# A change to a kernel

A Trainium2 kernel in raw Bass. Each change is traced through the code before it is run; then its result is given, and at the end why.

## The inputs

From the reference program:

~~~python
D_MODEL = 1024
BATCH = 1
SEQ = 512
DEPTH = 1
MIX_WIDTH = D_MODEL
N_BRANCH = 3
CONV_A_K = 3
CONF_K = 31
CHUNK = 128
SGU_HEADS = 8
SGU_HEAD_DIM = MIX_WIDTH // SGU_HEADS
D_FF = 4 * D_MODEL
EPS = 1e-6
IN_COLS = 3 * MIX_WIDTH + 2 * MIX_WIDTH + 2 * MIX_WIDTH + N_BRANCH * D_MODEL
SPLITS = tuple(int(s) for s in np.cumsum([MIX_WIDTH] * 7 + [D_MODEL] * 2))
kernel_name = "hybrid_conv_sgu_gated_block"
_drawn_inputs = setup_inputs
def setup_inputs(seed: int = 0) -> dict:
    key = jax.random.key(seed)
    ks = jax.random.split(key, 24)
    n = jax.random.normal
    f32 = jnp.float32
    def gain(k, shape):
        return 1.0 + 0.05 * n(k, shape, f32)
    return {
        "x": n(ks[0], (BATCH, SEQ, D_MODEL), f32),
        "norm_mix_pre": gain(ks[1], (DEPTH, D_MODEL)),
        "norm_mix_post": gain(ks[2], (DEPTH, D_MODEL)),
        "norm_ffn_pre": gain(ks[3], (DEPTH, D_MODEL)),
        "norm_ffn_post": gain(ks[4], (DEPTH, D_MODEL)),
        "w_in": n(ks[5], (DEPTH, D_MODEL, IN_COLS), f32) * D_MODEL ** -0.5,
        "conv_a_w": n(ks[6], (DEPTH, CONV_A_K, MIX_WIDTH), f32) * CONV_A_K ** -0.5,
        "conf_dw_w": n(ks[7], (DEPTH, CONF_K, MIX_WIDTH), f32) * CONF_K ** -0.5,
        "conf_dw_b": 0.02 * n(ks[8], (DEPTH, MIX_WIDTH), f32),
        "conf_ln_g": gain(ks[9], (DEPTH, MIX_WIDTH)),
        "conf_ln_b": 0.02 * n(ks[10], (DEPTH, MIX_WIDTH), f32),
        "sgu_ln_g": gain(ks[11], (DEPTH, MIX_WIDTH)),
        "sgu_ln_b": 0.02 * n(ks[12], (DEPTH, MIX_WIDTH), f32),
        "sgu_ws": n(ks[13], (DEPTH, SGU_HEADS, CHUNK, CHUNK), f32) * CHUNK ** -0.5,
        "sgu_b": 1.0 + 0.1 * n(ks[14], (DEPTH, SGU_HEADS, CHUNK), f32),
        "w_branch": n(ks[15], (DEPTH, N_BRANCH, MIX_WIDTH, D_MODEL), f32) * MIX_WIDTH ** -0.5,
        "w_out": n(ks[16], (DEPTH, D_MODEL, D_MODEL), f32) * D_MODEL ** -0.5,
        "w_ff1": n(ks[17], (DEPTH, D_MODEL, D_FF), f32) * D_MODEL ** -0.5,
        "w_ff2": n(ks[18], (DEPTH, D_FF, D_MODEL), f32) * D_FF ** -0.5,
    }
def setup_inputs(seed=0):
    import zlib
    import numpy as np
    out = dict(_drawn_inputs(seed))
    spreads = {}
    factors = {'conf_dw_b': 4.471,
     'conf_ln_g': 2.931,
     'conf_ln_b': 8.0,
     'sgu_ln_g': 4.687,
     'sgu_ln_b': 8.0}
    for name, (base, spread) in spreads.items():
        noise = np.random.default_rng([zlib.crc32(name.encode()), seed]).standard_normal(out[name].shape)
        drawn = base * np.exp(spread * noise) if base else spread * noise
        out[name] = __import__('jax').numpy.asarray(drawn.astype(out[name].dtype))
    for name, factor in factors.items():
        out[name] = (out[name] * factor).astype(out[name].dtype)
    return out
~~~

## The kernel

This version passes the check below. Parts that the changes do not touch are left out, as marked.

~~~python
from contextlib import ExitStack
import concourse.bass as bass
from concourse import mybir
F32 = mybir.dt.float32
F32R = mybir.dt.float32r
ALU = mybir.AluOpType
ACT = mybir.ActivationFunctionType
P = 128
D = 1024
SEQ = 512
KT = D // P
CH = SEQ // P
HALF = D // 2
CONV_A = 3
CONF_K = 31
PAD = CONF_K - 1
QUARTERS = 4
EPS = 1e-6
ROOT_D = 32
assert ROOT_D ** 2 == D
RING = 4
RAW = 2
WARM = 10
X_LOADS = ((0,), (1,), (2, 3), (4, 5), (6, 7))
SUMSQ_BEFORE = {0: (0, 1), 1: (2, 3)}
NORMED_BEHIND = {4: (0, 1, 2, 3), 5: (4, 5, 6, 7)}
COL_A = 0
COL_CONF = COL_A + CONV_A
COL_CONF_B = COL_CONF + CONF_K
COL_LN_G = COL_CONF_B + 1
COL_LN_B = COL_LN_G + 1
COL_SGU_G = COL_LN_B + 1
COL_SGU_B = COL_SGU_G + 1
COLS = COL_SGU_B + 1
ROW_MIX_POST, ROW_FFN_PRE, ROW_FFN_POST = range(3)
U_V = 0
U_MIX = U_V + 2 * CH
PER_TILE = 6
U_GATE = U_MIX + PER_TILE * KT
U_OUT = U_GATE + 3 * 2 * KT
U_FF = U_OUT + KT
HALF_T = SEQ // 2
UP, DOWN = 0, 1
ORDER = ((1, 2, 5, 3, 6, 7, 4), (5, 1, 2, 3, 6, 7, 4))
PER_BLOCK = 2 * len(ORDER[UP])
PER_QUARTER = 2 * PER_BLOCK
UNITS = U_FF + QUARTERS * PER_QUARTER
BLOCK_UNITS = KT
SET_OF = {1: "11", 2: "12", 4: "22", 5: "22-21", 3: "21+12-11-22", 6: "21-22-11", 7: "11-21"}
X_DONE = {"11": 4, "12": 4, "22": 7, "22-21": 8, "21+12-11-22": 9, "21-22-11": 10, "11-21": 11}
H_ORDER = ("22", "22-21", "11", "12", "21+12-11-22", "21-22-11", "11-21")
H_SLOT = {"22": 4, "22-21": 0, "11-21": 0, "11": 1, "21-22-11": 1, "12": 2, "21+12-11-22": 3}
LOADED = {1: (0, 0), 2: (1, 0), 3: (1, 1), 5: (0, 0)}
ADDED = {5: (0, 1), 6: (1, 1), 4: (1, 0), 7: (0, 1)}
SLOTS = 10
def slot_of(f, product):
    return {1: 0, 2: 2, 3: 6, 7: 6}.get(product, 8 if f == DOWN else 4)
def ff_unit(q, f, product, h):
    return U_FF + q * PER_QUARTER + f * PER_BLOCK + 2 * ORDER[f].index(product) + h
def piece_of(u):
    q, n = divmod(u - U_FF, PER_QUARTER)
    f, n = divmod(n, PER_BLOCK)
    return q, f, ORDER[f][n // 2], n % 2
def stands_alone(u):
    return piece_of(u)[:3] == (QUARTERS - 1, DOWN, 7)
def is_loaded(u):
    return piece_of(u)[2] in LOADED or stands_alone(u)
def by_dma(u):
    return piece_of(u)[2] in (5, 6, 4) or stands_alone(u)
def ff_slot(u):
    _, f, product, h = piece_of(u)
    return (4 if stands_alone(u) else slot_of(f, product)) + h
def earlier_in_slot(u):
    return [v for v in range(U_FF, u) if ff_slot(v) == ff_slot(u)]
def ff_loads(u):
    many = sum(is_loaded(v) for v in earlier_in_slot(u))
    return 16 * (U_FF // RAW + 2 * many + 1 if ff_slot(u) < RAW else many + 1)
def side_loads(q, f):
    return 16 * (U_FF // RAW + 2 * (2 * q + f) + 2)
def sums_beside(q, f, h):
    return 2 * (2 * q + f) + h + 1
def sums_in_slot(u):
    return 16 * (sum(by_dma(v) for v in earlier_in_slot(u)) + 1)
def source(u, added=False):
    q, f, product, h = piece_of(u)
    k_half, n_half = (ADDED if added else LOADED)[3 if not added and stands_alone(u) else product]
    if f == DOWN:
        k_half = 1 - k_half
    at = 2 * (2 * k_half + n_half) if f == UP else CH * n_half + 2 * k_half
    return U_FF + (2 * q + f) * BLOCK_UNITS + at + h
def up_bank(q, product):
    return 4 if product == 2 else 2 * (q % 2) if product in (1, 6, 7, 4) else 2 - 2 * (q % 2)
def down_bank(q, product):
    return 6 if product == 2 else up_bank(q, product)
ON_TOP_OF = {6: 1, 7: 6, 4: 7, 3: 5}
ADDS = {1: (1, 0, 1), 2: (1, 0, 1), 5: (0, 1, -1), 3: (1, 1, -1), 6: (1, 1, -1), 7: (0, 1, -1), 4: (0, 0, 1)}
FIRST_SUMS = tuple((0, product) for product in (5, 1, 3, 4))
def is_read(q, product):
    return product != 2 or q == QUARTERS - 1
def sums_after(q, product, t):
    earlier = sum(2 * is_read(p, n) for p in range(q) for n in ORDER[DOWN])
    for n in ORDER[DOWN]:
        if n == product:
            return earlier + t + 1
        earlier += 2 * is_read(q, n)
SOURCE = {"22": "22", "11": "11", "12": "12", "22-21": "22", "11-21": "21", "21-22-11": "11",
          "21+12-11-22": "12"}
FINAL = (2, 3, 0, 1)
SQUARES = ((2, 0), (3, 0), (2, 1), (3, 1), (0, 1), (1, 1), (0, 0), (1, 0))
LAST_PRODUCT = {(1, 0): 2, (1, 1): 6, (0, 1): 7, (0, 0): 4}
TAPS_OWN = (4, 4, 3, 4)
TAPS_NEXT = (3, 3)
N_OWN, N_NEXT = sum(TAPS_OWN), sum(TAPS_NEXT)
N_LATE = CONF_K - 1 - N_OWN - N_NEXT
BLOCKS = ((0, 0), (1, 0), (2, 0), (0, 1), (1, 1), (2, 1), (3, 0), (3, 1))
BLOCK_PIECES = ([(n, piece) for n in range(2) for piece in range(CH - 1)] +
                [(n, CH - 1) for n in range(2)] +
                [(n, piece) for n in range(2, len(BLOCKS)) for piece in range(CH)])
class Count:
    def __init__(self, first, i=None, per=0):
        self.first, self.i, self.per = first, i, per
    def plus(self, n):
        return Count(self.first + n, self.i, self.per)
    def times(self, n, more=0):
        here = n * self.first + more
        return here if self.i is None else self.i * (n * self.per) + here
    @property
    def ring(self):
        return self.first % RING
    @property
    def raw(self):
        return self.first % RAW
    def loads(self):
        here = 16 * (self.first // RAW + 1)
        return here if self.i is None else self.i * (16 * self.per // RAW) + here
def build(nc, x_d, xt_d, gain_d, units_d, cols_d, rows_d, ws_d, bs_d, out_d):
    kept_d = nc.dram_tensor("mixed_kept", (SEQ, D), F32, kind="Internal").ap()
    with ExitStack() as ctx:
        place = {}
        def sb(name, shape, dt=F32):
            place[name] = -(-nc.sbuf_base // 32) * 32
            return ctx.enter_context(nc.sbuf_tensor(name, shape, dt))
        def over(name, shape, first, skip=0, dt=F32):
            return nc.alloc_sbuf_tensor_at(name, shape, dt, offset=place[first] + 4 * skip)
        def sem(name):
            return ctx.enter_context(nc.semaphore(name))
        raw = sb("raw", [P, RAW, D])
        w_hi = sb("w_hi", [P, RING, D], F32R)
# ... lines 149 to 153 left out
        c_hi = sb("c_hi", [P, KT, SEQ], F32R)
        c_lo = sb("c_lo", [P, KT, SEQ], F32R)
# ... lines 156 to 177 left out
        row_rstd = y_s
        cols = sb("cols", [P, KT, COLS])
        ident = sb("ident", [P, P])
# ... lines 181 to 188 left out
        rstd = sb("rstd", [P, 4 * CH])
        power = sb("power", [P, CH])
        gain = sb("gain", [P, KT])
        ps = ctx.enter_context(nc.psum_tensor("ps", [P, 8, 512], F32))
# ... lines 193 to 196 left out
        def set_over(name, first, skip=0, many=4):
            return over(name, [P, many, CH, HALF_T], first, skip * D, dt=F32R)
# ... lines 199 to 210 left out
        def plain(name, first, skip=0):
            return over(name, [P, CH, HALF_T], first, skip * D)
# ... lines 213 to 225 left out
        x_again = sem("x_again")
        gain_loaded = sem("gain_loaded")
        table_ready = sem("table_ready")
        xt_loaded = [sem(f"xt_loaded{n}") for n in range(len(X_LOADS))]
        half_loaded = sem("half_loaded")
        half_hi = sem("half_hi")
        half_lo = sem("half_lo")
        gained_hi = sem("gained_hi")
        gained_lo = sem("gained_lo")
        rstd_spread = sem("rstd_spread")
        row_rstd_ready = sem("row_rstd_ready")
        xn_ready = sem("xn_ready")
        rows_again = sem("rows_again")
        cols_loaded = sem("cols_loaded")
        spatial_loaded = [sem(f"spatial_loaded{n}") for n in range(2)]
        w_hi_ready = sem("w_hi_ready")
        w_lo_ready = sem("w_lo_ready")
        unit_done = sem("unit_done")
        consts_ready = sem("consts_ready")
        cols_scaled = sem("cols_scaled")
        sumsq_ready = sem("sumsq_ready")
        meansq_step = sem("meansq_step")
        rstd_ready = sem("rstd_ready")
# ... lines 249 to 315 left out
        def block_whole(engine, c, half, before, first_unit):
            if c < CH - 1:
                engine.wait_ge(block_done, before + BLOCKS.index((c, half)) + 1)
            else:
                engine.wait_ge(unit_done, first_unit + CH * (half + 1))
# ... lines 321 to 323 left out
            def load(unit, slot):
                sp.dma_start(raw[:, slot, :], units_d[unit]).then_inc(raw_loaded[slot], 16)
            def x_load(c):
                sp.dma_start(resid[:, c, :], x_d[c * P:(c + 1) * P, :]).then_inc(x_loaded[c], 16)
            def xt_load(n):
                ks = X_LOADS[n]
                sp.dma_start(xt[:, ks[0]:ks[-1] + 1, :], xt_d[ks[0]:ks[-1] + 1].rearrange("k p t -> p k t")
                             ).then_inc(xt_loaded[n], 16)
# ... lines 332 to 371 left out
            def side_load(q, f):
                for h in range(2):
                    sp.wait_ge(w_lo_ready, ff_unit(q, f, 1, h) + 1)
                    sp.dma_start(slots[h], units_d[source(ff_unit(q, f, 7, h), added=True)]
                                 ).then_inc(raw_loaded[h], 16)
# ... lines 377 to 385 left out
            def behind_sums(q, f, product):
                u = ff_unit(q, f, product, 1)
                sp.wait_ge(raw_added[ff_slot(u)], sums_in_slot(u))
# ... lines 389 to 423 left out
        def _(pool):
            nc.gpsimd.memset(power[:, :], -0.5).then_inc(consts_ready, 1)
            nc.gpsimd.memset(ident[:, :], 0.0).then_inc(consts_ready, 1)
            nc.gpsimd.memset(mean_of[:, :], 1.0 / D).then_inc(consts_ready, 1)
            nc.gpsimd.memset(ones[:, :].bitcast(F32), 1.0).then_inc(consts_ready, 1)
            pool.wait_ge(consts_ready, 4)
            nc.gpsimd.affine_select(out=ident[:, :], in_=ident[:, :], compare_op=ALU.not_equal,
                                    fill=1.0, base=0, pattern=[[-1, P]],
                                    channel_multiplier=1).then_inc(consts_ready, 1)
            steps = 0
            def inverse_rms(n, column, second=None):
                nonlocal steps
                pool.wait_ge(sumsq_ready, max(column, second or 0) + 1)
                other = 0.0 if second is None else sumsq[:, second:second + 1]
                nc.gpsimd.tensor_scalar(meansq[:, n:n + 1], sumsq[:, column:column + 1], other, EPS,
                                        ALU.add, ALU.add).then_inc(meansq_step, 1)
                steps += 1
                pool.wait_ge(meansq_step, steps)
                nc.gpsimd.tensor_tensor(rstd[:, n:n + 1], meansq[:, n:n + 1], power[:, 0:1],
                                        ALU.pow).then_inc(rstd_ready, 1)
            for c in range(CH):
                inverse_rms(c, c)
            def load_spatial(j, slot):
                pool.dma_start(ws_raw[:, slot, :], ws_d[j]).then_inc(spatial_loaded[slot], 16)
                pool.dma_start(bs_row[:, slot, :],
                               bs_d[j:j + 1, :].to_broadcast([P, P])).then_inc(spatial_loaded[slot], 16)
            def mask_spatial(slot, loads):
                pool.wait_ge(spatial_loaded[slot], loads)
                nc.gpsimd.affine_select(out=ws_raw[:, slot, :], in_=ws_raw[:, slot, :],
                                        compare_op=ALU.is_ge, fill=0.0, base=0, pattern=[[1, P]],
                                        channel_multiplier=-1).then_inc(ws_masked, 1)
            for j in range(2):
                load_spatial(j, j)
            pool.wait_ge(bn_ready, 3 * CH)
            nc.gpsimd.tensor_scalar(v_rstd[:, 0, :], mv[:, :, 1], 1.0, EPS, ALU.mult,
                                    ALU.add).then_inc(v_rstd_ready, 1)
            pool.wait_ge(v_rstd_ready, 1)
            nc.gpsimd.tensor_tensor(v_rstd[:, 1, :], v_rstd[:, 0, :], power[:, :],
                                    ALU.pow).then_inc(v_rstd_ready, 1)
            for j in range(KT):
                if j >= 2:
                    pool.wait_ge(s_step, 3 * (j - 1))
                    load_spatial(j, j % 2)
                mask_spatial(j % 2, 32 * (j // 2 + 1))
            for j in range(KT):
                pool.wait_ge(conf_tap, KT * (N_OWN + N_NEXT) + N_LATE * (j + 1))
                if j == 0:
                    pool.wait_ge(s_step, 3 * KT)
                    nc.gpsimd.tensor_copy(u_act[:, :], conf[:, j, :]).then_inc(chan_sum, 1)
                else:
                    pool.wait_ge(chan_sum, j)
                    nc.gpsimd.tensor_tensor(u_act[:, :], u_act[:, :], conf[:, j, :],
                                            ALU.add).then_inc(chan_sum, 1)
            for j in range(1, KT):
                pool.wait_ge(squared, j + 1)
                if j > 1:
                    pool.wait_ge(sq_sum, j - 1)
                nc.gpsimd.tensor_tensor(nrm[:, 0, :], nrm[:, 0, :], nrm[:, j, :],
                                        ALU.add).then_inc(sq_sum, 1)
            def add_block(q, f, product, halves=(0, 1)):
                for h in halves:
                    u = ff_unit(q, f, product, h)
                    slot = ff_slot(u)
                    if is_loaded(u):
                        pool.wait_ge(raw_loaded[slot], ff_loads(u))
                    else:
                        pool.wait_ge(w_lo_ready, earlier_in_slot(u)[-1] + 1)
                    pool.dma_start(slots[slot], units_d[source(u, added=True)],
                                   accum_op=ALU.add).then_inc(raw_added[slot], 16)
# ... lines 493 to 520 left out
        def _(act):
            def copy_hi(dst, src, scale=1.0):
                return nc.scalar.activation(dst, src, ACT.Copy, scale=scale)
            def split_hi(u, into=None, free=True):
                act.wait_ge(raw_loaded[u.raw], u.loads())
                if free and u.first >= RING:
                    act.wait_ge(unit_done, u.times(1, 1 - RING))
                copy_hi(w_hi[:, u.ring, :] if into is None else into,
                        raw[:, u.raw, :]).then_inc(w_hi_ready, 1)
            def ff_hi(u, into=None, free=True):
                slot = ff_slot(u)
                q, f, product, h = piece_of(u)
                if by_dma(u):
                    act.wait_ge(raw_added[slot], sums_in_slot(u))
                elif product == 7:
                    act.wait_ge(summed, sums_beside(q, f, h))
                else:
                    act.wait_ge(raw_loaded[slot], ff_loads(u))
                if free:
                    act.wait_ge(unit_done, u + 1 - RING)
                copy_hi(w_hi[:, u % RING, :] if into is None else into, slots[slot]).then_inc(w_hi_ready, 1)
            def after(u):
                act.wait_ge(unit_done, u.times(1, 1))
            def sum_squares(n, src, dump):
                nc.scalar.activation(dump, src, ACT.Square, scale=1 / ROOT_D,
                                     accum_out=sumsq[:, n:n + 1]).then_inc(sumsq_ready, 1)
            act.dma_start(xt[:, 0, :], xt_d[0]).then_inc(xt_loaded[0], 16)
            act.dma_start(gain[:, :], gain_d).then_inc(gain_loaded, 16)
            act.dma_start(xt[:, 1, :], xt_d[1]).then_inc(xt_loaded[1], 16)
            act.wait_ge(consts_ready, 1)
            nc.scalar.activation(sumsq[:, 0:CH], power[:, :], ACT.Copy).then_inc(table_ready, 1)
            def gain_hi(n):
                act.wait_ge(xt_loaded[n], 16)
                for k in X_LOADS[n]:
                    nc.scalar.activation(c_hi[:, k, :], xt[:, k, :], ACT.Copy,
                                         scale=gain[:, k:k + 1]).then_inc(gained_hi, 1)
            act.wait_ge(half_loaded, 16)
            copy_hi(w_hi[:, 0, 0:HALF], raw[:, 0, 0:HALF]).then_inc(half_hi, 1)
            act.wait_ge(gain_loaded, 16)
            gain_hi(0)
            act.wait_ge(raw_loaded[0], 16)
            copy_hi(w_hi[:, 0, HALF:], raw[:, 0, HALF:]).then_inc(w_hi_ready, 1)
            gain_hi(1)
            for n in range(1, CH):
                gain_hi(n + 1)
                split_hi(Count(n))
            def xn_hi(ks):
                for k in ks:
                    act.wait_ge(xn_ready, k + 1)
                    copy_hi(a_hi[:, k, :], xt[:, k, :]).then_inc(act_hi_ready, 1)
            for n in range(2 * CH):
                u = Count(U_V + n)
                after(u)
                for c in SUMSQ_BEFORE.get(n, ()):
                    act.wait_ge(x_loaded[c], 16)
                    if c == 0:
                        act.wait_ge(table_ready, 1)
                    if c >= 2:
                        act.wait_ge(sumsq_ready, c - 1)
                    sum_squares(c, resid[:, c, :].rearrange("p (b n) -> p b n", b=2),
                                ps[:, CH + 2 * (c % 2):CH + 2 * (c % 2) + 2, :])
                split_hi(u.plus(RING))
                if n == CH - 2:
                    act.wait_ge(rstd_spread, 1)
                    nc.scalar.activation(row_rstd[:, :], ps[:, 2 * CH - 1, :], ACT.Copy).then_inc(row_rstd_ready, 1)
                xn_hi(NORMED_BEHIND.get(n, ()))
                if n % CH == CH - 1:
                    half = n // CH
                    for c in range(CH):
                        act.wait_ge(rstd_ready, c + 1)
                        nc.scalar.activation(by_token[:, c, half * HALF:(half + 1) * HALF],
                                             ps[:, half * CH + c, :], ACT.Gelu_apprx_tanh,
                                             scale=rstd[:, c:c + 1]).then_inc(v_ready, 1)
            def mix_tile(u, j, b):
                tile = j.times(1)
# ... lines 596 to 601 left out
                split_hi(u.plus(1 + RING))
                act.wait_ge(cols_scaled, 1)
                act.wait_ge(glu_ready, j.times(1, 1))
                nc.scalar.activation(conf[:, tile, :], glu[:, tile, 0:SEQ], ACT.Identity,
# ... lines 606 to 611 left out
                nc.scalar.activation(v_tile[:, :, :], by_token[:, :, bass.ds(j.times(P), P)],
                                     ACT.Copy).then_inc(v_tile_ready, 1)
                after(u.plus(2))
                if j.first:
                    act.wait_ge(prod_ready, j.times(1))
                nc.scalar.activation(h_copy, ps[:, 2, :], ACT.Copy).then_inc(h_copied, 1)
                split_hi(u.plus(2 + RING))
                after(u.plus(3))
# ... lines 620 to 642 left out
            def gate(u, n, b):
                after(u)
                if n.first >= 2:
                    act.wait_ge(gated, n.times(1, -1))
                nc.scalar.activation(duo[:, b, :], ps[:, 2 * b, :], ACT.Tanh,
                                     scale=0.5).then_inc(gate_ready, 1)
                split_hi(u.plus(RING))
            def behind_branch(u):
                after(u.plus(1))
                split_hi(u.plus(1 + RING))
# ... lines 653 to 697 left out
            def first_ff(units):
                for n in units:
                    act.wait_ge(unit_done, U_OUT + n + 1)
                    ff_hi(U_FF + n, free=False)
            def part(c):
                return slice(c % 2 * P, (c % 2 + 1) * P)
# ... lines 704 to 724 left out
            def x_difference_hi(name, done):
                act.wait_ge(x_diff, done)
                copy_hi(xs_hi[name], x_of[name][:, :, :]).then_inc(x_hi_ready, 1)
# ... lines 728 to 743 left out
            def done(q, f, product, h):
                act.wait_ge(unit_done, ff_unit(q, f, product, h) + 1)
            def split_behind(q, f, product, h):
                u = ff_unit(q, f, product, h) + RING
                if u < UNITS:
                    ff_hi(u)
            def keep(q, product, name, h=None):
                bank = up_bank(q, product)
                if h is None:
                    dst, src = h_of[name][:, :, :], ps[:, bank:bank + 2, :]
                    src = src.rearrange("p b (e t) -> p (b e) t", e=2)
                else:
                    dst = h_of[name][:, 2 * h:2 * h + 2, :]
                    src = ps[:, bank + h, :].rearrange("p (e t) -> p e t", e=2)
                nc.scalar.activation(dst, src, ACT.Copy).then_inc(kept, 1)
            def rectify(q, n, name, sign):
                h = h_of[name][:, :, :]
                nc.scalar.activation(h, h, ACT.Relu, scale=sign).then_inc(rectified, 1)
                act.wait_ge(rectified, 4 * q + n)
                nc.scalar.activation(h, h, ACT.Square).then_inc(hidden, 1)
            def set_hi(q, name):
                copy_hi(hs_hi[name], h_of[SOURCE[name]][:, :, :]).then_inc(set_hi_ready, 1)
            for q in range(QUARTERS):
# ... lines 767 to 832 left out
                for product in ORDER[DOWN]:
# ... lines 834 to 843 left out
                    for n, (c, half) in enumerate(SQUARES):
# ... lines 845 to 847 left out
                        if n >= 2:
                            act.wait_ge(sumsq_ready, 4 * CH + n - 1)
                        sum_squares(4 * CH + n, by_token[:, c, half * HALF:(half + 1) * HALF],
                                    ps[:, 4 + n % 2, :])
                        if (c, 1 - half) in SQUARES[:n]:
                            last = 3 * CH + FINAL.index(c)
                            act.wait_ge(sumsq_ready, 4 * CH + n + 1)
                            act.wait_ge(meansq_step, last + 1)
                            nc.scalar.activation(rstd[:, last:last + 1], sumsq[:, 4 * CH + n:4 * CH + n + 1],
                                                 ACT.Sqrt, bias=meansq[:, last:last + 1]).then_inc(end_root, 1)
        @block.vector
        def _(dve):
            def lo(dst, src, hi, scale=None):
                if scale is None:
                    return nc.vector.tensor_tensor(dst, src, hi, ALU.subtract)
                return nc.vector.scalar_tensor_tensor(out=dst, in0=src, scalar=scale, in1=hi,
                                                      op0=ALU.mult, op1=ALU.subtract)
            def split_lo(u, into=None, hi=None):
                dve.wait_ge(w_hi_ready, u.times(1, 1))
                lo(w_lo[:, u.ring, :] if into is None else into, raw[:, u.raw, :],
                   w_hi[:, u.ring, :] if hi is None else hi).then_inc(w_lo_ready, 1)
            def ff_lo(u, into=None, hi=None):
                dve.wait_ge(w_hi_ready, u + 1)
                lo(w_lo[:, u % RING, :] if into is None else into, slots[ff_slot(u)],
                   w_hi[:, u % RING, :] if hi is None else hi).then_inc(w_lo_ready, 1)
            def after(u):
                dve.wait_ge(unit_done, u.times(1, 1))
            def gain_lo(n):
                for k in X_LOADS[n]:
                    dve.wait_ge(gained_hi, k + 1)
                    nc.vector.scalar_tensor_tensor(out=c_lo[:, k, :], in0=xt[:, k, :], scalar=gain[:, k:k + 1],
                                                   in1=c_hi[:, k, :], op0=ALU.mult,
                                                   op1=ALU.subtract).then_inc(gained_lo, 1)
            dve.wait_ge(half_hi, 1)
            lo(w_lo[:, 0, 0:HALF], raw[:, 0, 0:HALF], w_hi[:, 0, 0:HALF]).then_inc(half_lo, 1)
            dve.wait_ge(gain_loaded, 16)
            gain_lo(0)
            dve.wait_ge(w_hi_ready, 1)
            lo(w_lo[:, 0, HALF:], raw[:, 0, HALF:], w_hi[:, 0, HALF:]).then_inc(w_lo_ready, 1)
            gain_lo(1)
            for n in range(1, CH):
                gain_lo(n + 1)
                split_lo(Count(n))
            dve.wait_ge(cols_loaded, 16)
            taps = cols[:, :, COL_CONF:COL_CONF + CONF_K]
            nc.vector.tensor_scalar(taps, taps, 0.5, None, ALU.mult).then_inc(cols_scaled, 1)
            def statistics(half):
                for c in range(CH):
                    dve.wait_ge(v_ready, half * CH + c + 1)
                    nc.vector.bn_stats(bn[:, c, half, :],
                                       by_token[:, c, half * HALF:(half + 1) * HALF]).then_inc(bn_ready, 1)
            for n in range(2 * CH):
                u = Count(U_V + n)
                after(u)
                split_lo(u.plus(RING))
                ks = NORMED_BEHIND.get(n, ())
                for k in ks:
                    dve.wait_ge(row_rstd_ready, 1)
                    nc.vector.scalar_tensor_tensor(out=xt[:, k, :], in0=xt[:, k, :], scalar=gain[:, k:k + 1],
                                                   in1=row_rstd[:, :], op0=ALU.mult,
                                                   op1=ALU.mult).then_inc(xn_ready, 1)
                for k in ks:
                    dve.wait_ge(act_hi_ready, k + 1)
                    lo(a_lo[:, k, :], xt[:, k, :], a_hi[:, k, :]).then_inc(act_lo_ready, 1)
                if n == CH + 1:
                    statistics(0)
            statistics(1)
            dve.wait_ge(bn_ready, 2 * CH)
            for c in range(CH):
                nc.vector.bn_aggr(mv[:, c, :], bn[:, c, :, :]).then_inc(bn_ready, 1)
            dve.wait_ge(v_rstd_ready, 2)
            for c in range(CH):
                nc.vector.tensor_scalar(by_token[:, c, :], by_token[:, c, :], mv[:, c, 0:1],
                                        v_rstd[:, 1, c:c + 1], ALU.subtract, ALU.mult).then_inc(v_normed, 1)
            nc.vector.memset(glu[:, :, 0:PAD], 0.0).then_inc(pads_ready, 1)
            nc.vector.memset(prod[:, 0:CONV_A - 1], 0.0).then_inc(pads_ready, 1)
            dve.wait_ge(pads_ready, 2)
            def conf_taps(tile, first, many, before):
                for n in range(many):
                    k = first + n
                    if not (isinstance(before(n), int) and before(n) == 0):
                        dve.wait_ge(conf_tap, before(n))
                    nc.vector.scalar_tensor_tensor(
                        out=conf[:, tile, :], in0=glu[:, tile, k:k + SEQ],
                        scalar=cols[:, tile, COL_CONF + k:COL_CONF + k + 1], in1=conf[:, tile, :],
                        op0=ALU.mult, op1=ALU.add).then_inc(conf_tap, 1)
            def mix_tile(u, j, b, first):
                tile = j.times(1)
                own = 0
                late = 0
                def taps_own(step):
                    nonlocal own
                    done = own
                    own += TAPS_OWN[step]
                    conf_taps(tile, 1 + done, TAPS_OWN[step],
                              lambda n: j.times(N_OWN + N_NEXT, done + n))
                def taps_next(step):
                    nonlocal late
                    if first:
                        return
                    done = late
                    late += TAPS_NEXT[step]
                    conf_taps(j.times(1, -1), 1 + N_OWN + done, TAPS_NEXT[step],
                              lambda n: j.times(N_OWN + N_NEXT, done + n - N_NEXT))
# ... lines 952 to 1082 left out
            def part(c):
                return slice(c % 2 * P, (c % 2 + 1) * P)
            def x_lo(name, done, at=slice(0, HALF_T)):
                dve.wait_ge(x_hi_ready, done)
                lo(xs_lo[name][:, :, at], x_of[name][:, :, at], xs_hi[name][:, :, at]).then_inc(x_lo_ready, 1)
# ... lines 1088 to 1131 left out
            def minus(dst, first, second):
                return nc.vector.scalar_tensor_tensor(out=dst[:, :, :], in0=first[:, :, :], scalar=-1.0,
                                                      in1=second[:, :, :], op0=ALU.mult, op1=ALU.subtract)
            def done(q, f, product, h):
                dve.wait_ge(unit_done, ff_unit(q, f, product, h) + 1)
            def split_behind(q, f, product, h):
                u = ff_unit(q, f, product, h) + RING
                if u < UNITS:
                    ff_lo(u)
            def sum_beside(q, f, h):
                slot = slots[slot_of(f, 7) + h]
                dve.wait_ge(raw_loaded[h], side_loads(q, f))
                dve.wait_ge(w_lo_ready, ff_unit(q, f, 3, h) + 1)
                nc.vector.tensor_tensor(slot, slot, slots[h], ALU.add).then_inc(summed, 1)
            def join(q, product, name, h=None):
                bank = up_bank(q, product)
                if h is None:
                    at, src = h_of[name][:, :, :], ps[:, bank:bank + 2, :].rearrange("p b (e t) -> p (b e) t", e=2)
                else:
                    at = h_of[name][:, 2 * h:2 * h + 2, :]
                    src = ps[:, bank + h, :].rearrange("p (e t) -> p e t", e=2)
                nc.vector.tensor_tensor(at, src, at, ALU.add).then_inc(joined, 1)
            def set_lo(q, name):
                dve.wait_ge(set_hi_ready, len(H_ORDER) * q + H_ORDER.index(name) + 1)
                lo(hs_lo[name], h_of[SOURCE[name]][:, :, :], hs_hi[name]).then_inc(set_lo_ready, 1)
            def difference(q, n, first, second):
                nc.vector.tensor_tensor(h_of[first if n == 1 else second][:, :, :], h_of[first][:, :, :],
                                        h_of[second][:, :, :], ALU.subtract).then_inc(hidden_diff, 1)
            def half_of(n_half):
                return slice(n_half * HALF, (n_half + 1) * HALF)
            def add_product(q, product, t):
                m_half, n_half, sign = ADDS[product]
                if sums_after(q, product, t) > 2:
                    dve.wait_ge(mlp_sum, sums_after(q, product, t) - 2)
                y = by_token[:, 2 * m_half + t, half_of(n_half)]
                src = ps[:, down_bank(q, product) + t, :]
                if (q, product) in FIRST_SUMS:
                    nc.vector.tensor_scalar(y, src, float(sign), None, ALU.mult).then_inc(mlp_sum, 1)
                else:
                    nc.vector.tensor_tensor(y, y, src, ALU.add if sign > 0 else ALU.subtract
                                            ).then_inc(mlp_sum, 1)
            def weigh(c, half):
                nc.vector.tensor_tensor(last_weighted[c][:, half_of(half)], by_token[:, c, half_of(half)],
                                        end_row[:, half_of(half)], ALU.mult).then_inc(out_weighted, 1)
# ... lines 1176 to 1326 left out
        def _(pe):
            def products(bank, left_hi, left_lo, right_hi, right_lo, first, final, on_top=False):
                nc.tensor.matmul(ps[:, bank, :], left_hi, right_hi, start=first, stop=False,
                                 skip_group_check=on_top)
                nc.tensor.matmul(ps[:, bank, :], left_hi, right_lo, start=False, stop=False,
                                 skip_group_check=on_top)
                return nc.tensor.matmul(ps[:, bank, :], left_lo, right_hi, start=False, stop=final,
                                        skip_group_check=on_top)
            def ready(u):
                pe.wait_ge(w_lo_ready, u.times(1, 1))
            def channel_unit(u, hi, low, bank, before_tile=None):
                ready(u)
                for k in range(KT):
                    if before_tile:
                        before_tile(k)
                    w = slice(k * P, (k + 1) * P)
                    mm = products(bank, w_hi[:, u.ring, w], w_lo[:, u.ring, w], hi[:, k, :], low[:, k, :],
                                  k == 0, k == KT - 1)
                mm.then_inc(unit_done, 1)
            def token_block(c, piece, hi, low, right_hi, right_lo, bank):
                for n in range(2):
                    k = 2 * piece + n
                    t, w = slice(c * P, (c + 1) * P), slice(n * HALF, (n + 1) * HALF)
                    mm = products(bank, hi[:, k, t], low[:, k, t], right_hi[:, w], right_lo[:, w],
                                  k == 0, k == KT - 1)
                return mm
            def token_unit(u, piece, half, hi, low, before_block={}):
                ready(u)
                for c in range(CH):
                    if c in before_block:
                        before_block[c]()
                    mm = token_block(c, piece, hi, low, w_hi[:, u.ring, :], w_lo[:, u.ring, :],
                                     half * CH + c)
                mm.then_inc(unit_done, 1)
            def turn(n, c, banks):
                pe.wait_ge(normed, n + 1)
                for g in range(2):
                    for k in range(4):
                        at = (4 * g + k) * P
                        mm = nc.tensor.transpose(ps[:, banks + g, k * P:(k + 1) * P],
                                                 by_token[:, c, at:at + P], ident[:, :])
                    mm.then_inc(turned, 1)
            def resident_products(first_unit, hi, low, second_hi, second_lo, before_piece, between):
                for n, piece in BLOCK_PIECES:
                    c, half = BLOCKS[n]
# ... lines 1372 to 1379 left out
                    if c == CH - 1:
                        mm.then_inc(unit_done, 1)
                    elif piece == CH - 1:
                        mm.then_inc(block_done, 1)
                    between(n, piece)
            def keep_warm(many):
                for _ in range(many):
                    nc.tensor.matmul(ps[:, 7, :], ones[:, :], ones[:, :].unsqueeze(1).to_broadcast([P, CH, P]),
                                     start=True, stop=True)
            pe.wait_ge(consts_ready, 4)
            keep_warm(WARM)
            def unit_0(left, right, k, start=False):
                w = slice(k * HALF, (k + 1) * HALF)
                for c in range(CH):
                    mm = nc.tensor.matmul(ps[:, c, :], left[:, k, c * P:(c + 1) * P], right[:, 0, w],
                                          start=start, stop=False)
                return mm
            for k in range(2):
                pe.wait_ge(gained_hi, k + 1)
                if k == 0:
                    pe.wait_ge(half_hi, 1)
                else:
                    pe.wait_ge(w_hi_ready, 1)
                unit_0(c_hi, w_hi, k, k == 0)
                if k == 0:
                    pe.wait_ge(half_lo, 1)
                else:
                    ready(Count(U_V))
                unit_0(c_hi, w_lo, k)
                pe.wait_ge(gained_lo, k + 1)
                mm = unit_0(c_lo, w_hi, k)
            mm.then_inc(unit_done, 1)
            def spread():
                pe.wait_ge(consts_ready, 5)
                pe.wait_ge(rstd_ready, CH)
                for c in range(CH):
                    mm = nc.tensor.matmul(ps[:, 2 * CH - 1, c * P:(c + 1) * P], rstd[:, c:c + 1].to_broadcast([P, P]),
                                          ident[:, :], start=True, stop=True)
                mm.then_inc(rstd_spread, 1)
            for n in range(1, CH):
                pe.wait_ge(gained_lo, 2 * n + 2)
                token_unit(Count(U_V + n), n, 0, c_hi, c_lo, {2: spread} if n == CH - 1 else {})
            for n in range(CH, 2 * CH):
                token_unit(Count(U_V + n), n % CH, n // CH, c_hi, c_lo,
                           {CH - 1: lambda: pe.wait_ge(row_rstd_ready, 1)} if n == CH else {})
            pe.wait_ge(act_lo_ready, KT)
            with pe.Fori(0, KT // 2) as i:
                for b in range(2):
                    j = Count(b, i, 2)
                    for n in range(PER_TILE):
                        channel_unit(Count(U_MIX + PER_TILE * b + n, i, 2 * PER_TILE), a_hi, a_lo, n)
                    pe.wait_ge(v_tile_ready, j.times(1, 1))
                    pe.wait_ge(ws_masked, j.times(1, 1))
                    nc.tensor.matmul(ps[:, 7, 0:P], ones[:, :].bitcast(F32), ws_raw[:, b, :], start=True, stop=True)
                    for c in range(CH):
                        mm = nc.tensor.matmul(ps[:, 6, c * P:(c + 1) * P], v_tile[:, c, :],
                                              ws_raw[:, b, :], start=True, stop=True)
                    mm.then_inc(spatial_done, 1)
            def pair(u, hi, low, b, whole=None):
                channel_unit(u, a_hi, a_lo, 2 * b)
                if whole is not None:
                    pe.wait_ge(whole, KT)
                channel_unit(u.plus(1), hi, low, 2 * b + 1)
# ... lines 1443 to 1445 left out
            for j in range(KT):
                pair(Count(U_GATE + 2 * KT + 2 * j), c_hi, c_lo, j % 2, y_s_lo)
                if j == 1:
                    pe.wait_ge(chan_sum, KT)
                    nc.tensor.matmul(ps[:, 4, :], mean_of[:, :], u_act[:, :], start=True,
                                     stop=True).then_inc(stat_done, 1)
                if j == 4:
                    pe.wait_ge(sq_sum, KT - 1)
                    nc.tensor.matmul(ps[:, 5, :], mean_of[:, :], nrm[:, 0, :], start=True,
                                     stop=True).then_inc(stat_done, 1)
            first_gate = Count(U_GATE + 4 * KT)
            channel_unit(first_gate, a_hi, a_lo, 0)
            channel_unit(first_gate.plus(1), b_hi, b_lo, 1, lambda k: pe.wait_ge(y_c_lo, k + 1))
            pair(first_gate.plus(2), b_hi, b_lo, 1)
            with pe.Fori(0, KT // 2 - 1) as i:
                for b in range(2):
                    pair(Count(U_GATE + 4 * KT + 4 + 2 * b, i, 4), b_hi, b_lo, b)
            def turn_between(n, piece):
                for c in range(CH - 1):
                    if (n, piece) == (BLOCKS.index((c, 1)) + 2, 1):
                        turn(c, c, 2 * c)
            resident_products(U_OUT, c_hi, c_lo, a_hi, a_lo,
                              lambda piece: pe.wait_ge(merged_lo, 2 * piece + 2), turn_between)
            def on(product):
                return product in ON_TOP_OF
# ... lines 1471 to 1488 left out
            def down_tile(q, product, t):
                hi, low = hs_hi[SET_OF[product]], hs_lo[SET_OF[product]]
                again = on(product) or (product == 2 and q > 0)
                at = slice(t * P, (t + 1) * P)
                for k in range(CH):
                    u = ff_unit(q, DOWN, product, k // 2)
                    w = slice(k % 2 * HALF, (k % 2 + 1) * HALF)
                    mm = products(down_bank(q, product) + t, hi[:, k, at], low[:, k, at],
                                  w_hi[:, u % RING, w], w_lo[:, u % RING, w], k == 0 and not again,
                                  k == CH - 1, again)
                return mm
            def up_bank_free(q, product, h):
                if product in (1, 5) and q and h == 0:
                    pe.wait_ge(mlp_sum, sums_after(q - 1, {1: 3, 5: 4}[product], 1))
                elif product == 2 and q == 0 and h == 0:
                    pe.wait_ge(x_lo_ready, 6)
                elif product == 2 and h == 0:
                    pe.wait_ge(joined, 5 * q - 4)
                elif product in (3, 6):
                    pe.wait_ge(kept, 5 * q + {3: 3, 6: 1}[product] + h)
                elif product in (7, 4):
                    pe.wait_ge(joined, 5 * q + {7: 2, 4: 4}[product] + h)
            def down_bank_free(q, product, t):
                if product == 5 and t == 0:
                    pe.wait_ge(kept, 5 * q + 5)
                elif product == 1 and t == 0:
                    pe.wait_ge(rectified, 4 * q + 4)
                elif on(product):
                    pe.wait_ge(mlp_sum, sums_after(q, ON_TOP_OF[product], t))
# ... lines 1518 to 1533 left out
SILU_TILES = {5: (0,), 6: (1, 2, 3), 7: (4, 5, 6, 7)}
def resident(buffer, n):
    return buffer[:, 2 * n:2 * n + 2, :].rearrange("p k t -> p (k t)")
def kernel(x, norm_mix_pre, norm_mix_post, norm_ffn_pre, norm_ffn_post, w_in, conv_a_w, conf_dw_w,
# ... lines 1538 to 1542 left out
    def channel_units(w):
        return w.reshape(KT, P, -1, P).transpose(2, 1, 0, 3).reshape(-1, P, D)
    def token_units(w):
        return w.reshape(CH, 2, P, 2, HALF).transpose(3, 0, 2, 1, 4).reshape(-1, P, D)
# ... lines 1547 to 1549 left out
    def interleave(*parts):
        return np.stack([channel_units(p) for p in parts], axis=1).reshape(-1, P, D)
# ... lines 1552 to 1571 left out
    ins = [nc.dram_tensor(name, a.shape, F32, kind="ExternalInput").ap() for name, a in arrays.items()]
    out = nc.dram_tensor("y_out", (SEQ, D), F32, kind="ExternalOutput").ap()
# ... lines 1574 to 1577 left out
~~~

## The check

Each version is built for the chip and then run in the instruction-level simulator with its race detector on. The run must end, and the outputs must be finite and agree with the reference within bounds. A version can fail by a data race, a semaphore race, a deadlock, NaN or inf, wrong values, a read of memory that it has not written, or a refusal by the build. The simulator fills memory that was never written with NaN and refuses most reads of bytes that still belong to an earlier tile.

## Change 1, to the kernel above

~~~diff
--- before.py
+++ after.py
@@ -135,6 +135,7 @@
         return here if self.i is None else self.i * (16 * self.per // RAW) + here
 def build(nc, x_d, xt_d, gain_d, units_d, cols_d, rows_d, ws_d, bs_d, out_d):
     kept_d = nc.dram_tensor("mixed_kept", (SEQ, D), F32, kind="Internal").ap()
+    rstd_d = nc.dram_tensor("row_rstd", (CH, P), F32, kind="Internal").ap()
     with ExitStack() as ctx:
         place = {}
         def sb(name, shape, dt=F32):
@@ -232,7 +233,7 @@
         half_lo = sem("half_lo")
         gained_hi = sem("gained_hi")
         gained_lo = sem("gained_lo")
-        rstd_spread = sem("rstd_spread")
+        rstd_stored = sem("rstd_stored")
         row_rstd_ready = sem("row_rstd_ready")
         xn_ready = sem("xn_ready")
         rows_again = sem("rows_again")
@@ -443,6 +444,9 @@
                                         ALU.pow).then_inc(rstd_ready, 1)
             for c in range(CH):
                 inverse_rms(c, c)
+            pool.wait_ge(rstd_ready, CH)
+            pool.dma_start(rstd_d.rearrange("c p -> p c"), rstd[:, 0:CH],
+                           allow_slow_non_contiguous=True).then_inc(rstd_stored, 16)
             def load_spatial(j, slot):
                 pool.dma_start(ws_raw[:, slot, :], ws_d[j]).then_inc(spatial_loaded[slot], 16)
                 pool.dma_start(bs_row[:, slot, :],
@@ -454,6 +458,9 @@
                                         channel_multiplier=-1).then_inc(ws_masked, 1)
             for j in range(2):
                 load_spatial(j, j)
+            pool.wait_ge(rstd_stored, 16)
+            pool.dma_start(row_rstd[:, :].rearrange("p (c t) -> p c t", c=CH),
+                           rstd_d.unsqueeze(0).to_broadcast([P, CH, P])).then_inc(row_rstd_ready, 16)
             pool.wait_ge(bn_ready, 3 * CH)
             nc.gpsimd.tensor_scalar(v_rstd[:, 0, :], mv[:, :, 1], 1.0, EPS, ALU.mult,
                                     ALU.add).then_inc(v_rstd_ready, 1)
@@ -554,8 +561,6 @@
                 for k in X_LOADS[n]:
                     nc.scalar.activation(c_hi[:, k, :], xt[:, k, :], ACT.Copy,
                                          scale=gain[:, k:k + 1]).then_inc(gained_hi, 1)
-            act.wait_ge(half_loaded, 16)
-            copy_hi(w_hi[:, 0, 0:HALF], raw[:, 0, 0:HALF]).then_inc(half_hi, 1)
             act.wait_ge(gain_loaded, 16)
             gain_hi(0)
             act.wait_ge(raw_loaded[0], 16)
@@ -580,9 +585,6 @@
                     sum_squares(c, resid[:, c, :].rearrange("p (b n) -> p b n", b=2),
                                 ps[:, CH + 2 * (c % 2):CH + 2 * (c % 2) + 2, :])
                 split_hi(u.plus(RING))
-                if n == CH - 2:
-                    act.wait_ge(rstd_spread, 1)
-                    nc.scalar.activation(row_rstd[:, :], ps[:, 2 * CH - 1, :], ACT.Copy).then_inc(row_rstd_ready, 1)
                 xn_hi(NORMED_BEHIND.get(n, ()))
                 if n % CH == CH - 1:
                     half = n // CH
@@ -878,6 +880,8 @@
                     nc.vector.scalar_tensor_tensor(out=c_lo[:, k, :], in0=xt[:, k, :], scalar=gain[:, k:k + 1],
                                                    in1=c_hi[:, k, :], op0=ALU.mult,
                                                    op1=ALU.subtract).then_inc(gained_lo, 1)
+            dve.wait_ge(half_loaded, 16)
+            nc.vector.tensor_copy(w_hi[:, 0, 0:HALF], raw[:, 0, 0:HALF]).then_inc(half_hi, 1)
             dve.wait_ge(half_hi, 1)
             lo(w_lo[:, 0, 0:HALF], raw[:, 0, 0:HALF], w_hi[:, 0, 0:HALF]).then_inc(half_lo, 1)
             dve.wait_ge(gain_loaded, 16)
@@ -888,9 +892,6 @@
             for n in range(1, CH):
                 gain_lo(n + 1)
                 split_lo(Count(n))
-            dve.wait_ge(cols_loaded, 16)
-            taps = cols[:, :, COL_CONF:COL_CONF + CONF_K]
-            nc.vector.tensor_scalar(taps, taps, 0.5, None, ALU.mult).then_inc(cols_scaled, 1)
             def statistics(half):
                 for c in range(CH):
                     dve.wait_ge(v_ready, half * CH + c + 1)
@@ -902,7 +903,7 @@
                 split_lo(u.plus(RING))
                 ks = NORMED_BEHIND.get(n, ())
                 for k in ks:
-                    dve.wait_ge(row_rstd_ready, 1)
+                    dve.wait_ge(row_rstd_ready, 16)
                     nc.vector.scalar_tensor_tensor(out=xt[:, k, :], in0=xt[:, k, :], scalar=gain[:, k:k + 1],
                                                    in1=row_rstd[:, :], op0=ALU.mult,
                                                    op1=ALU.mult).then_inc(xn_ready, 1)
@@ -911,6 +912,9 @@
                     lo(a_lo[:, k, :], xt[:, k, :], a_hi[:, k, :]).then_inc(act_lo_ready, 1)
                 if n == CH + 1:
                     statistics(0)
+            dve.wait_ge(cols_loaded, 16)
+            taps = cols[:, :, COL_CONF:COL_CONF + CONF_K]
+            nc.vector.tensor_scalar(taps, taps, 0.5, None, ALU.mult).then_inc(cols_scaled, 1)
             statistics(1)
             dve.wait_ge(bn_ready, 2 * CH)
             for c in range(CH):
@@ -1350,11 +1354,9 @@
                     mm = products(bank, hi[:, k, t], low[:, k, t], right_hi[:, w], right_lo[:, w],
                                   k == 0, k == KT - 1)
                 return mm
-            def token_unit(u, piece, half, hi, low, before_block={}):
+            def token_unit(u, piece, half, hi, low):
                 ready(u)
                 for c in range(CH):
-                    if c in before_block:
-                        before_block[c]()
                     mm = token_block(c, piece, hi, low, w_hi[:, u.ring, :], w_lo[:, u.ring, :],
                                      half * CH + c)
                 mm.then_inc(unit_done, 1)
@@ -1409,19 +1411,13 @@
                 pe.wait_ge(gained_lo, k + 1)
                 mm = unit_0(c_lo, w_hi, k)
             mm.then_inc(unit_done, 1)
-            def spread():
-                pe.wait_ge(consts_ready, 5)
-                pe.wait_ge(rstd_ready, CH)
-                for c in range(CH):
-                    mm = nc.tensor.matmul(ps[:, 2 * CH - 1, c * P:(c + 1) * P], rstd[:, c:c + 1].to_broadcast([P, P]),
-                                          ident[:, :], start=True, stop=True)
-                mm.then_inc(rstd_spread, 1)
             for n in range(1, CH):
                 pe.wait_ge(gained_lo, 2 * n + 2)
-                token_unit(Count(U_V + n), n, 0, c_hi, c_lo, {2: spread} if n == CH - 1 else {})
+                token_unit(Count(U_V + n), n, 0, c_hi, c_lo)
+            pe.wait_ge(sumsq_ready, CH)
             for n in range(CH, 2 * CH):
-                token_unit(Count(U_V + n), n % CH, n // CH, c_hi, c_lo,
-                           {CH - 1: lambda: pe.wait_ge(row_rstd_ready, 1)} if n == CH else {})
+                token_unit(Count(U_V + n), n % CH, n // CH, c_hi, c_lo)
+            pe.wait_ge(consts_ready, 5)
             pe.wait_ge(act_lo_ready, KT)
             with pe.Fori(0, KT // 2) as i:
                 for b in range(2):
~~~

### Trace

1. The hunks in order.
- New internal DRAM tensor `rstd_d`, shape (4, 128), fp32.
- Semaphore `rstd_spread` is replaced by `rstd_stored`.
- Pool: waits `rstd_ready >= 4`, DMAs `rstd[:, 0:4]` to `rstd_d` viewed "c p -> p c", increments `rstd_stored` by 16.
- Pool: waits `rstd_stored >= 16`, DMAs `rstd_d` broadcast into `row_rstd` (alias of `y_s`), increments `row_rstd_ready` by 16.
- ACT: the `half_loaded` wait and the copy into `w_hi[:, 0, 0:HALF]` are removed.
- ACT: the `rstd_spread` wait and the copy from bank 7 to `row_rstd` are removed.
- DVE: gains the `half_loaded` wait and a `tensor_copy` into `w_hi[:, 0, 0:HALF]`, incrementing `half_hi`.
- DVE: the `taps` scaling (`cols_loaded`, `cols_scaled`) moves behind the unit loop.
- DVE: the `row_rstd_ready` wait goes from 1 to 16.
- PE: `before_block` and `spread` (bank 7) are removed; `sumsq_ready >= 4` is added before units 4 to 7, `consts_ready >= 5` after them.

2. Store of `rstd`. Does it read finished columns? `inverse_rms(c, c)` for c = 0..3 increments `rstd_ready` to 1, 2, 3, 4, and `pool.wait_ge(rstd_ready, CH)` stands before the DMA. Source shape is [128, 4], destination view [128, 4]; element (p, c) lands at `rstd_d[c, p]`. All 512 elements are written once. Later writes to `rstd` use columns 4 and above (`last = 3 * CH + ...` gives 12 to 15), disjoint from the four read.

3. Load of `row_rstd`. The Trainium skill, "DMA: Bandwidth & Descriptors", states that two DMAs of one queue are not ordered and that the second must wait on the first's full completion count. `pool.wait_ge(rstd_stored, 16)` is that wait; one DMA alone increments the semaphore. The destination [128, 4, 128] takes its partition from dim 0 and names each element once; the same page allows a repeating source. Value check: `row_rstd[p, c*128+t] = rstd_d[c, t] = rstd[t, c]`. The old matmul gave `out[m, n] = sum_k rstd[k, c] * ident[k, n] = rstd[n, c]`, the same. `rstd_d` is fp32 in DRAM; the declaration of `y_s` is left out, and the GpSimd queue may cast in any case.

4. Is `row_rstd` free when the DMA writes it? The allocation of `y_s` and any overlay on it are left out. The old write came after `after(U_V+2)`, both `sum_squares` rounds and `rstd_spread`, issued after blocks 0 and 1 of unit 3. The new write comes after `rstd_ready >= 4`, hence `sumsq_ready >= 4`, hence ACT's `after` of unit 1 (`unit_done >= 2`). It can land up to about two units earlier. The printed buffers in use then include `raw`, `w_hi`, `w_lo`, `xt`, `c_hi`, `c_lo`, `resid`; no printed line places `y_s` over one. The reader is DVE at n = 4 and 5, each behind `dve.wait_ge(row_rstd_ready, 16)`; the only increment is the single 16. Later writers of `y_s` follow `act_lo_ready >= 8`, which DVE raises after those reads.

5. The moved `half_hi` copy. DVE now runs: wait `half_loaded >= 16`, `tensor_copy`, wait `half_hi >= 1`, `lo(...)`. The Trainium skill, "VectorE: DVE Perf Modes", warns that a same-engine read after write needs a semaphore; `dve.wait_ge(half_hi, 1)` supplies it. PE waits `half_hi >= 1` at k = 0. ACT writes `w_hi[:, 0, HALF:]`, other bytes. The ACT wait on `half_loaded` went away: ACT's first read is `raw[:, 0, HALF:]` under `raw_loaded[0] >= 16`. The reload of `raw` slot 0 is in left-out lines; `w_lo_ready >= 1` comes from a DVE instruction queued after the new copy and after the wait on `half_hi`. The overwrite of `w_hi` ring 0 by `split_hi(u.plus(RING))` at n = 0 follows `unit_done >= 1`, behind PE's `half_hi` and `half_lo` waits. The output dtype is F32R; DVE already writes `c_lo`, declared F32R, but with other instructions. On `tensor_copy` to float32r the Trainium skill does not say. Whatever rounding it makes, `lo` computes `raw - hi` from the stored value, so the split stays consistent.

6. PSUM banks 4 to 7. Writers: `keep_warm` (bank 7), ACT `sum_squares` for c = 0, 2 (banks 4, 5) and c = 1, 3 (banks 6, 7), then units 4 to 7 (`half * CH + c` = 4..7). Is `keep_warm` before ACT's c = 1 dump? ACT passes `after(u)` with `unit_done >= 1`; matmuls complete in program order, so yes. Formerly `spread` ordered the dumps before unit 4 through `rstd_ready >= 4`. Now `pe.wait_ge(sumsq_ready, CH)` does: increments 1 and 2 at n = 0, 3 and 4 at n = 1, attached to the activations. A fifth increment belongs to a much later phase behind PE. Unit 4 starts each bank with `start = (k == 0)`, piece 0, so the dumped data are overwritten. Nothing on ACT reads bank 7 before n = 7, so dropping the PE wait on `row_rstd_ready` leaves no reader unguarded.

7. Cycle search. PE waits `sumsq_ready >= 4` after unit 3; ACT needs only `unit_done >= 2` and `x_loaded` for it. DVE at n = 4 waits `unit_done >= 5`, does `split_lo(8)`, then waits `row_rstd_ready`; Pool's chain needs only `sumsq_ready >= 4`. Pool's wait `bn_ready >= 12` comes after the load is issued. ACT's `xn_hi` at n = 4 waits on `xn_ready`, raised after that. Unit 5 needs `w_lo_ready >= 6`, from DVE n = 1; unit 7 needs 8, from n = 3. No loop forms.

8. `consts_ready >= 5`. PE needs `ident` first in `turn`; the new wait stands before the mix loop. The count is 4 memsets plus `affine_select`, issued behind Pool's wait for 4. It reaches 5 early and stays.

9. Moved `taps` scaling. Readers of `cols`: ACT `mix_tile` waits `cols_scaled >= 1`; DVE `conf_taps` comes later. In the printed ACT lines the wait follows `split_hi(u.plus(1 + RING))`; lines 596 to 601 are left out. DVE reaches the scaling after n = 7, which needs `unit_done >= 8` and `w_hi_ready >= 12` (`split_hi(11)` at ACT n = 7), not ACT's `mix_tile`. Does DVE read `taps` too soon? Between lie `statistics(1)`, waits on `bn_ready >= 8` and `pads_ready >= 2`, which are met only by later DVE instructions completing, and `conf` is first written by ACT behind `cols_scaled`. A left-out read of `cols` on ACT before its `cols_scaled` wait would have lacked `cols_loaded` cover in the same way earlier, since ACT's printed lines never wait on it. A DVE read of other columns is still behind `cols_loaded`.

10. Weighing. No fault certain on any schedule was found in the printed lines. Open points, by order met: a build objection to `tensor_copy` into F32R or to the broadcast DMA; then an unseen overlay under `y_s` hit by the earlier write. The riskiest new access is the DRAM round trip of `rstd`, closed by `pool.wait_ge(rstd_stored, 16)` and `dve.wait_ge(row_rstd_ready, 16)`; next, unit 4 writing banks 4 to 7, closed by `pe.wait_ge(sumsq_ready, CH)`. The version should pass.

Verdict before the run: it passes the check (chance of passing: 82 in 100).

### Result

The version passed the check.

## Why change 1 passed

A near version failed with a data race:

~~~text
PsumBankConflict: PSUM bank conflict (core 0): PE WRITE(ps) and the earlier Activation WRITE(ps) both use PSUM bank 4, partitions 0-31, and nothing orders them: the earlier instruction is Activation instruction #20 and engine PE is only synchronized with Activation instructions through #19.
Prior Instruction I-621 : ACT Activation wait:S[sumsq_ready]>=1 out=[dt.float32@ps_set+2048:[[4096, 128], [1, 1024]], dt.float32@sumsq_set+2:[[24, 128], [1, 1]]] in=[dt.float32@conf_set+2048:[[4096, 128], [1, 1024]], 0, 0.03125, 0] func=ActivationFunctionType.Square  update:S[sumsq_ready]++1
[cut]
~~~

From that version to this one:

~~~diff
--- before.py
+++ after.py
@@ -1415,4 +1415,5 @@
                 pe.wait_ge(gained_lo, 2 * n + 2)
                 token_unit(Count(U_V + n), n, 0, c_hi, c_lo)
+            pe.wait_ge(sumsq_ready, CH)
             for n in range(CH, 2 * CH):
                 token_unit(Count(U_V + n), n % CH, n // CH, c_hi, c_lo)
~~~

The weakest place was PSUM banks 4 to 7. ScalarE's `sum_squares` dumps into `ps[:, CH + 2 * (c % 2):CH + 2 * (c % 2) + 2, :]`: banks 4 and 5 for c = 0 and 2, banks 6 and 7 for c = 1 and 3. Unit 4 then writes bank `half * CH + c`, 4 to 7. In the earlier kernel `spread` ordered these through `pe.wait_ge(rstd_ready, CH)`, which follows all four dumps; the change deletes `spread`. The added `pe.wait_ge(sumsq_ready, CH)` restores the order, since each dump increments `sumsq_ready` itself.

The near version lacks only that line. Its message names I-621, a `Square` waiting `sumsq_ready>=1`, which fits c = 2 (`c - 1` = 1); offset 2048 is bank 4 at 512 values a bank, and `sumsq_set+2` is column 2. The TensorE instruction is cut from the message; by the code it is unit 4's first matmul, the first TensorE write to bank 4. There TensorE reaches unit 4 on `w_lo_ready >= 5`, behind `split_hi(4)` at n = 0, which precedes the dumps of n = 1.

The rule is stated by the message and by the Trainium skill, "PSUM — Partial Sum Buffer": two engines on one bank and quadrant need a semaphore, else a collision error. The DRAM round trip holds through `pool.wait_ge(rstd_stored, 16)` and `dve.wait_ge(row_rstd_ready, 16)`. A chip run: not run.

The trace in hindsight. Step 6 decided it: it saw that deleting `spread` removed the order between the dumps and unit 4, and that `pe.wait_ge(sumsq_ready, CH)` replaces it. One sentence of step 9 is false: a ScalarE read of `cols` before the `cols_scaled` wait did have cover earlier. `dve.wait_ge(cols_loaded, 16)` then stood before `split_lo(4)`, which unit 4 and so `unit_done >= 5` follow. The move behind n = 7 removes that indirect order, and the pass shows that no left-out read raced for lack of it. Step 7's "only" also omits the `raw_loaded` wait in `split_hi(4)`, which ScalarE passes before the dumps of n = 1. Steps 3 and 4 rested on the left-out `y_s` declaration, step 5 on the left-out reload of `raw`, steps 6 and 9 partly on left-out ScalarE lines. The pass settles, for the check only, step 10's doubts: the build accepts the `tensor_copy` into `w_hi` and the broadcast DMA, and the earlier `row_rstd` write races with nothing. Step 10 ranked the banks second; the near version failed there.

To carry over. When a block is deleted from an engine's stream, list each wait inside it and what it ordered indirectly, including scratch dumps into PSUM banks that a later matmul reuses. A dump nobody reads still needs a semaphore before TensorE writes the same bank and quadrant.
